# A change to a kernel

A Trainium2 kernel in raw Bass. Each change is traced through the code before it is run; then its result is given, and at the end why.

## The inputs

From the reference program:

~~~python
D_MODEL = 1024
BATCH = 1
SEQ = 256
DEPTH = 2
PLE_DIM = 256
N_NORMS = 6
EPS = 1e-6
D_RNN = 1024
N_RNN_BLOCKS = 16
RNN_BLOCK = D_RNN // N_RNN_BLOCKS
CONV_WIDTH = 4
LRU_C = 8.0
N_DIFF_HEADS = 8
DIFF_HEAD_DIM = 64
DIFF_V_DIM = 2 * DIFF_HEAD_DIM
D_QK = N_DIFF_HEADS * 2 * DIFF_HEAD_DIM
D_ATTN = N_DIFF_HEADS * DIFF_V_DIM
ROPE_THETA = 10000.0
Q_BLOCK = 128
D_FF = 3584
N_EXPERTS = 8
TOP_K = 2
N_DENSE_LAYERS = (DEPTH + 1) // 2
N_MOE_LAYERS = DEPTH // 2
D_IN = 2 * D_RNN + 2 * D_QK + D_ATTN + 2 * D_MODEL
SPLIT_POINTS = (D_RNN, 2 * D_RNN, 2 * D_RNN + D_QK, 2 * D_RNN + 2 * D_QK,
                2 * D_RNN + 2 * D_QK + D_ATTN, 2 * D_RNN + 2 * D_QK + D_ATTN + D_MODEL)
kernel_name = 'hybrid_rglru_diffattn_moe_block'
~~~

The reference program's inputs, by name, type and shape:

~~~text
x: float32 [1, 256, 1024]
p: float32 [2, 1, 256, 256]
positions: int32 [1, 256]
norm_g: float32 [2, 6, 1024]
w_in: float32 [2, 1024, 7168]
conv_w: float32 [2, 4, 1024]
conv_b: float32 [2, 1024]
lru_wa: float32 [2, 16, 64, 64]
lru_ba: float32 [2, 1024]
lru_wx: float32 [2, 16, 64, 64]
lru_bx: float32 [2, 1024]
lru_lam: float32 [2, 1024]
diff_lambda: float32 [2, 4, 64]
subln_g: float32 [2, 128]
w_proj_a: float32 [2, 1024, 1024]
w_proj_b: float32 [2, 1024, 1024]
w_out: float32 [2, 1024, 1024]
ffn_w_gate: float32 [1, 1024, 3584]
ffn_w_up: float32 [1, 1024, 3584]
ffn_w_down: float32 [1, 3584, 1024]
router_w: float32 [1, 1024, 8]
moe_w_gate: float32 [1, 8, 1024, 3584]
moe_w_up: float32 [1, 8, 1024, 3584]
moe_w_down: float32 [1, 8, 3584, 1024]
ple_w_proj: float32 [2, 256, 1024]
ple_w_gate: float32 [2, 1024, 1024]
~~~

## The kernel

This version passes the check below. Parts that the changes do not touch are left out, as marked.

~~~python
import math
from contextlib import ExitStack
import numpy as np
import concourse.bass as bass
from concourse import mybir
ALU = mybir.AluOpType
ACT = mybir.ActivationFunctionType
AX = mybir.AxisListType
F32 = mybir.dt.float32
F32R = mybir.dt.float32r
I32 = mybir.dt.int32
P = 128
D = 1024
SEQ = 256
DEPTH = 2
KT = D // P
BLK = SEQ // P
# ... lines 18 to 25 left out
EXPERTS = 8
NEG = -1e30
TOKENS = P
MAX_EXTRA = 3
MAX_JOBS = EXPERTS + MAX_EXTRA
# ... lines 31 to 33 left out
SPL = 3
MIX = 40
GU = 28
FFN = 42
PP0 = MIX
FFN0 = PP0 + 1
GATE0 = FFN0 + FFN
BASE = (0, GATE0 + 4)
PLEP1 = BASE[1] + MIX
MOE0 = PLEP1 + 1
GROUP = (1, 2, 3, 4, 0, 5, 6)
# ... lines 45 to 50 stand in the diff
                                   lru_bx, lru_lam, diff_lambda, subln_g, w_proj_a, w_proj_b, w_out, ffn_w_gate,
                                   ffn_w_up, ffn_w_down, router_w, moe_w_gate, moe_w_up, moe_w_down, ple_w_proj,
                                   ple_w_gate, inv_freq, out):
    ctx = ExitStack()
    with ctx:
        base0 = 16512
        cursor = [base0]
        def at(name, off, shape, dt=F32):
            return nc.alloc_sbuf_tensor_at(name, shape, dt, offset=off)
# ... lines 60 to 65 left out
        whi = [keep(f"whi{i}", [P, CH], F32R) for i in range(SPL)]
# ... lines 67 to 71 left out
        ONES = keep("ONES", [P, P])
        BEFORE = keep("BEFORE", [P, P])
        IOTA = keep("IOTA", [P, P])
        MASK = keep("MASK", [P, SEQ])
        COS = keep("COS", [P, SEQ])
# ... lines 77 to 83 left out
        RW = keep("RW", [P, KT, EXPERTS])
# ... lines 85 to 89 left out
        RT = keep("RT", [P, 14, BLK, EXPERTS])
# ... lines 91 to 93 left out
        JR = keep("JR", [P, BLK, MAX_JOBS + 1])
# ... lines 95 to 97 left out
        KB = 1024
        end = 229344
        a0 = arena
# ... lines 101 to 116 left out
        SGB = at("SGB", o_gel, [P, KT, SEQ])
# ... lines 118 to 120 left out
        Q = at("Q", o_q, [P, KT, SEQ])
        K = at("K", o_q + 8 * KB, [P, KT, SEQ])
        V = at("V", o_q + 16 * KB, [P, BLK, D])
        o_sga = o_q + 24 * KB
        SGA = at("SGA", o_sga, [P, KT, SEQ])
# ... lines 126 to 140 left out
        GROW = (at("GROW0", o_q, [P, D]), at("GROW1", a0 + 72 * KB, [P, D]), at("GROW2", o_q + 8 * KB, [P, D]),
                at("GROW3", o_q, [P, D]), at("GROW4", a0 + 12 * KB, [P, D]), at("GROW5", o_q + 8 * KB, [P, D]))
        ZG = (at("ZG0", o_q + 4 * KB, [P, D]), at("ZG1", a0 + 76 * KB, [P, D]), at("ZG2", o_q + 12 * KB, [P, D]),
              at("ZG3", o_q + 4 * KB, [P, D]), at("ZG4", a0 + 52 * KB, [P, D]), at("ZG5", o_q + 12 * KB, [P, D]))
        Z = (at("Z0", o_q, [P, BLK, D]), at("Z1", a0 + 16 * KB, [P, BLK, D]))
        HF = at("HF", o_rt, [P, KT, SEQ])
        HROW = at("HROW", o_rt + 8 * KB, [P, D])
        HTOK = at("HTOK", o_gel, [P, BLK, D])
        HTH = at("HTH", a0, [P, BLK, D], F32R)
        HTL = at("HTL", a0 + 8 * KB, [P, BLK, D], F32R)
        XGH = at("XGH", a0 + 16 * KB, [P, KT, TOKENS], F32R)
        XGL = at("XGL", a0 + 20 * KB, [P, KT, TOKENS], F32R)
        ATH = at("ATH", a0 + 24 * KB, [P, FT, TOKENS], F32R)
# ... lines 154 to 160 stand in the diff
        DSEL = at("DSEL", o_m, [P, BLK, TOKENS], F32R)
        DC = at("DC", o_m + 1 * KB, [P, BLK, TOKENS])
        S = at("S", o_m + 2 * KB, [P, SEQ])
        JT = at("JT", o_m + 3 * KB, [P, 2 + 2 * BLK, MAX_EXTRA, EXPERTS])
        MA = at("MA", o_q + 8 * KB, [P, 2, 512])
        Y = at("Y", o_m + 4 * KB, [P, D])
        o_l = o_q + 12 * KB
        LIST = at("LIST", o_l, [P, MAX_JOBS + 1, 2])
        NEXT = at("NEXT", o_l + 128, [P, 1], I32)
        WNOW = at("WNOW", o_l + 160, [P, 1])
        TW = at("TW", o_l + 192, [P, BLK, 2, 2])
# ... lines 172 to 177 stand in the diff
        R1 = at("R1", o_rt + 4 * KB, [98, P])
        R2 = at("R2", o_rt + 5 * KB, [P, P])
        DL = at("DL", o_rt + 6 * KB, [P, DEPTH * 4, HD])
# ... lines 181 to 191 left out
        h_rows = nc.dram_tensor("h_rows", (SEQ, D), F32, kind="Internal").ap()
        y_rows = nc.dram_tensor("y_rows", (SLOTS + 1, D), F32, kind="Internal").ap()
        lists = nc.dram_tensor("lists", (SLOTS + TOKENS, 2), F32, kind="Internal").ap()
        B = [ctx.enter_context(nc.psum_tensor(f"bank{i}", [P, 512], F32)) for i in range(8)]
# ... lines 196 to 200 left out
        s_pe = sem("s_pe")
# ... lines 202 to 268 left out
        s_hf = sem("s_hf")
# ... lines 270 to 282 left out
        r_lg = sem("r_lg")
        r_d = sem("r_d")
        r_e = sem("r_e")
        r_sel = sem("r_sel")
        r_rk = sem("r_rk")
        r_j = sem("r_j")
        r_ht = sem("r_ht")
        r_th = sem("r_th")
        r_tl = sem("r_tl")
        m_s = sem("m_s")
        m_d = sem("m_d")
        m_t0 = sem("m_t0")
        m_g = sem("m_g")
        m_gh = sem("m_gh")
        m_gl = sem("m_gl")
# ... lines 298 to 307 left out
        m_f = sem("m_f")
        m_pass = sem("m_pass")
        m_dc = sem("m_dc")
# ... lines 311 to 313 left out
        m_a = sem("m_a")
# ... lines 315 to 326 left out
        def half(h):
            return slice(512 * h, 512 * h + 512)
# ... lines 329 to 343 left out
        T_BANK = (((4, 6), (5, 7)), ((2, 3), (2, 3)), ((2, 3), (2, 3)), ((6, 7), (6, 7)), ((2, 3), (2, 3)),
# ... lines 345 to 347 left out
        def _(sp):
            def load(b, jobs, src, k):
                if isinstance(jobs, int) and b + FFN * jobs < RAW:
                    pass
                else:
                    sp.wait_ge(s_lo, 2 * (b - RAW + 1) + 2 * FFN * jobs)
                sp.dma_start(raw[b % RAW][:, :].rearrange("p (k n) -> p k n", k=k), src).then_inc(s_w[b % RAW], 16)
            def mixer(layer):
                b = BASE[layer]
                wi = rows(w_in[layer])
                for c in range(28):
                    if layer == 0 and c == 1:
                        sp.wait_ge(s_ld1, 16 * N_LD1)
                    if layer == 0 and c == 2:
# ... lines 362 to 364 left out
                        sp.dma_start(RW[:, :, :], rows(router_w[0])).then_inc(s_ld2, 16)
# ... lines 366 to 386 left out
            for blk in range(BLK):
                sp.dma_start(X[:, blk, :], x[0, P * blk:P * blk + P, :]).then_inc(s_ldx[blk], 16)
# ... lines 389 to 396 left out
            with sp.Fori(0, 2) as it:
                for s in range(2, 8):
                    for n, w in enumerate((gate, up)):
                        b = FFN0 + 2 * s + n
                        sp.wait_ge(s_lo, 2 * (b - RAW + 1) + 24 * it)
                        sp.dma_start(raw[b % RAW][:, :].rearrange("p (k n) -> p k n", k=8),
                                     w[:, :, bass.ds(it * 1536 + 256 * s, 256)]).then_inc(s_w[b % RAW], 16)
# ... lines 404 to 417 left out
            for blk in range(BLK):
                for h in range(2):
                    sp.wait_ge(s_xn, xcount(5, blk, h))
                    sp.dma_start(out[0, P * blk:P * blk + P, half(h)], X[:, blk, half(h)]).then_inc(s_out, 16)
            sp.wait_ge(s_out, 64)
        @block.gpsimd
        def _(pool):
            pool.memset(IDENT[:, :], 0.0).then_inc(s_pool, 1)
            pool.memset(SWAP[:, :], 0.0).then_inc(s_pool, 1)
            pool.memset(ONES[:, :], 1.0).then_inc(s_pool, 1)
            pool.memset(BEFORE[:, :], 1.0).then_inc(s_pool, 1)
# ... lines 429 to 431 left out
            pool.memset(JR[:, :, EXPERTS:], -1.0).then_inc(s_pool, 1)
            pool.memset(JC[:, :, EXPERTS:], 0.0).then_inc(s_pool, 1)
# ... lines 434 to 455 left out
            def gain_row(dst, layer, n, s):
                pool.dma_start(dst[:, :], norm_g[layer, n:n + 1].partition_broadcast(P)[:, 0, :]).then_inc(s, 16)
# ... lines 458 to 461 left out
            pool.wait_ge(s_pe, 2 * (FFN0 + FFN))
            gain_row(GROW[2], 0, 5, s_g)
            pool.wait_ge(s_pe, 2 * (GATE0 + 2))
# ... lines 465 to 478 left out
            pool.dma_start(y_rows[TOKENS * (EXPERTS - 1):SLOTS, :].rearrange("(j s) d -> s j d", s=TOKENS),
                           Y[:, :].unsqueeze(1).to_broadcast([P, MAX_EXTRA + 1, D])).then_inc(m_yd, 16)
            pool.dma_start(y_rows[SLOTS:SLOTS + 1, :], Y[0:1, :]).then_inc(m_yd, 16)
# ... lines 482 to 494 left out
            jobs = pool.value_load(JINFO[0:1, 0:1], min_val=EXPERTS, max_val=MAX_JOBS)
            with pool.Fori(0, jobs - 1) as j:
                pool.wait_ge(m_nx, j + 1)
                pool.wait_ge(m_gl, 2 * j + 2)
                pool.sem_inc(m_pass, 1)
                pool.indirect_dma_start(XROW[:, :], None, h_rows[:, :],
                                        bass.IndirectOffsetOnAxis(ap=NEXT[:, 0:1], axis=0)).then_inc(m_x, 16)
                pool.wait_ge(m_y, 2 * j + 4)
                pool.sem_inc(m_pass, 1)
                pool.dma_start(y_rows[bass.ds(TOKENS * j, TOKENS), :], Y[:, :]).then_inc(m_yd, 16)
            pool.wait_ge(m_nx, jobs)
            pool.wait_ge(m_gl, 2 * jobs)
            pool.sem_inc(m_pass, 1)
            pool.indirect_dma_start(XROW[:, :], None, h_rows[:, :],
                                    bass.IndirectOffsetOnAxis(ap=NEXT[:, 0:1], axis=0)).then_inc(m_x, 16)
# ... lines 510 to 518 stand in the diff
        @block.scalar
        def _(act):
            chain = [0]
            def link(ins):
                chain[0] += 1
                ins.then_inc(s_ac, 1)
                act.wait_ge(s_ac, chain[0])
            for s, n in ((m_s, 2), (m_y, 2)):
                act.sem_inc(s, n)
            def load(dst, src, s):
                act.dma_start(dst, src).then_inc(s, 16)
# ... lines 530 to 538 left out
            def hi(b, jobs=0):
                act.wait_ge(s_w[b % RAW], 16 * (b // RAW + 1) + 16 * (FFN // RAW) * jobs)
                for e in range(2):
                    if not (isinstance(jobs, int) and b + FFN * jobs < SPL):
                        act.wait_ge(s_pe, 2 * (b - SPL) + e + 1 + 2 * FFN * jobs)
                    r = slice(HC * e, HC * e + HC)
                    nc.scalar.activation(whi[b % SPL][:, r], raw[b % RAW][:, r], ACT.Copy).then_inc(s_hi, 1)
# ... lines 546 to 554 left out
            def square_z(n, b, h):
                if n in (0, 3):
                    if b == 0:
                        act.wait_ge(s_z, (1 if n == 0 else 8) + h)
                    else:
                        act.wait_ge(s_pe, 2 * (BASE[n // 3] + 36 + 2 * h + 2))
                    square(B[Z_BANK[b][h]][:, :], ssz(b, h), s_zq)
                elif n == 1:
                    if (b, h) == (1, 1):
                        act.wait_ge(s_pe, 2 * (FFN0 + FFN))
# ... lines 565 to 570 left out
            def root_z(n, b):
                act.wait_ge(s_zb, 2 * n + b + 1)
                act.wait_ge(s_zq, zcount(n, b, 1))
                nc.scalar.activation(stat(DZ, b), ssz(b, 1), ACT.Sqrt, bias=stat(BZ, b),
                                     scale=1.0 / D).then_inc(s_zs, 1)
# ... lines 576 to 582 left out
            def root_x(m, b):
                act.wait_ge(s_xb, 2 * m + b + 1)
                act.wait_ge(s_xq, 4 * m + 2 * b + 2)
                nc.scalar.activation(stat(DX, b), ssx(b, 1), ACT.Sqrt, bias=stat(BX, b),
                                     scale=1.0 / D).then_inc(s_xs, 1)
            def gained(m, b, h, dst, s):
                layer, n = m // 3, 2 * (m % 3)
                act.wait_ge(s_tp, tcount(m, b, h))
                bank = B[T_BANK[m][b][h]]
# ... lines 592 to 605 left out
            nc.scalar.activation(COS[:, :], TT[:, 1, :], ACT.Sin).then_inc(s_r1, 1)
# ... lines 607 to 633 left out
            def gate_functions(layer, j):
                for t in (2 * j, 2 * j + 1):
                    act.wait_ge(s_gt, KT * layer + t + 1)
                    bank = B[3 if t % 2 == 0 else 7]
# ... lines 638 to 644 left out
            def mixer(layer):
                b = BASE[layer]
                for c in range(MIX - 4):
# ... lines 648 to 697 left out
                    if 21 <= c < 29:
                        i = c - 21
                        dst = pair(SGA, i) if i < 4 else pair(SGB, i - 4)
                        act.wait_ge(s_evd, evd(layer, c - 1))
                        nc.scalar.activation(dst, dst, ACT.Tanh, scale=0.5).then_inc(s_tg, 1)
# ... lines 703 to 739 left out
            def embed(layer, b, h):
                if (b, h) == (1, 1):
                    act.wait_ge(s_pe, 2 * ((PP0, PLEP1)[layer] + 1))
                else:
                    act.wait_ge(s_pz, 3 * layer + 2 * b + h + 1)
                nc.scalar.activation(PP[layer][:, b, half(h)], B[PP_BANK[b][h]][:, :], ACT.Copy).then_inc(s_pp, 1)
            def gate(layer, jobs, b, h):
# ... lines 747 to 749 left out
                else:
                    act.wait_ge(s_pe, 2 * ((MOE0 if layer else GATE0) + 2 * h + 2) + 2 * FFN * jobs)
# ... lines 752 to 779 left out
            def dense(s, b, it):
                for n in range(2):
                    nb = b + n + SPL
                    act.wait_ge(s_w[nb % RAW], 16 * (nb // RAW + 1) + 32 * it)
                    for e in range(2):
                        act.wait_ge(s_pe, 2 * (b + n) + e + 1 + 24 * it)
                        r = slice(HC * e, HC * e + HC)
                        nc.scalar.activation(whi[nb % SPL][:, r], raw[nb % RAW][:, r], ACT.Copy).then_inc(s_hi, 1)
# ... lines 788 to 860 left out
            gained(4, 1, 0, HF, s_hf)
            gained(4, 1, 1, HF, s_hf)
# ... lines 863 to 868 left out
            hi(MOE0 + 1)
            for n in range(4):
                if n == 3:
                    act.wait_ge(r_d, 1)
                    nc.scalar.activation(SM[:, 52:54], SM[:, 50:52], ACT.Exp).then_inc(r_e, 1)
                act.wait_ge(r_ht, n + 1)
# ... lines 875 to 881 stand in the diff
            act.wait_ge(m_hd, 32)
            act.wait_ge(r_j, 1)
            jobs = act.value_load(JINFO[0:1, 0:1], min_val=EXPERTS, max_val=MAX_JOBS)
            with act.Fori(0, jobs) as j:
                nc.scalar.activation(JUNK[:, :], EPSC[:, :], ACT.Silu)
                for c in range(FFN):
                    if c == FFN - 1:
                        act.wait_ge(s_pe, 2 * (MOE0 + FFN) + 2 * FFN * j)
                        act.wait_ge(m_yd, 16 * j + 32)
                        act.wait_ge(m_nx, j + 1)
                        for h in range(2):
                            nc.scalar.activation(Y[:, half(h)], B[4 + h][:, :], ACT.Copy,
                                                 scale=WNOW[:, 0:1]).then_inc(m_y, 1)
                    hi(MOE0 + c + SPL, j)
# ... lines 896 to 904 left out
                    if c in TURN_X:
                        u = TURN_X.index(c)
                        act.wait_ge(m_g, 2 * j + u + 1)
                        nc.scalar.activation(XGH[:, 4 * u:4 * u + 4, :],
                                             B[7][:, :].rearrange("p (t s) -> p t s", t=4), ACT.Copy).then_inc(m_gh, 1)
# ... lines 910 to 940 left out
        def _(dve):
# ... lines 942 to 946 left out
            def link(ins):
                dve.wait_ge(s_dc, mark(ins))
# ... lines 949 to 953 left out
            def lo(b, jobs=0):
                for e in range(2):
                    lo_half(b, e, jobs)
            def lo_half(b, e, jobs=0):
                dve.wait_ge(s_hi, 2 * b + e + 1 + 2 * FFN * jobs)
# ... lines 959 to 966 left out
            def rest(m, b, h):
                layer, n = m // 3, 2 * (m % 3)
                dve.wait_ge(s_hh, hcount(m, b, h))
                bank = B[T_BANK[m][b][h]]
# ... lines 971 to 976 left out
            def bias_z(n, b):
                dve.wait_ge(s_zq, zcount(n, b, 0))
                v.tensor_scalar(stat(BZ, b), ssz(b, 0), 1.0 / D, EPS, ALU.mult, ALU.add).then_inc(s_zb, 1)
            def bias_x(m, b):
                dve.wait_ge(s_xq, 4 * m + 2 * b + 1)
                v.tensor_scalar(stat(BX, b), ssx(b, 0), 1.0 / D, EPS, ALU.mult, ALU.add).then_inc(s_xb, 1)
# ... lines 983 to 1000 left out
            def add_z(n, b):
                dve.wait_ge(s_zs, 2 * n + b + 1)
                link(v.reciprocal(stat(RZ, b), stat(DZ, b)))
                for h in range(2):
                    dve.wait_ge(s_dc, last_g[h])
                    v.scalar_tensor_tensor(out=X[:, b, half(h)], in0=ZG[n][:, half(h)], scalar=stat(RZ, b),
                                           in1=X[:, b, half(h)], op0=ALU.mult, op1=ALU.add).then_inc(s_xn, 1)
# ... lines 1008 to 1051 left out
            def rotate(layer, i):
                n = 8 * layer + i
                dst = pair(Q, i) if i < 4 else pair(K, i - 4)
# ... lines 1055 to 1058 left out
                v.tensor_tensor(dst, dst, QS[:, :, :], ALU.add).then_inc(s_qr, 1)
# ... lines 1060 to 1188 left out
            def embedded(layer, b, h):
# ... lines 1190 to 1193 left out
                v.tensor_tensor(z, z, PP[layer][:, b, half(h)], ALU.mult).then_inc(s_zp, 1)
# ... lines 1195 to 1333 left out
            bias_z(3, 1)
            lo(PLEP1)
# ... lines 1336 to 1338 left out
            lo(MOE0)
            gain_z(3, 1, 1)
            add_z(3, 1)
            def tokens(b):
                for h in range(2):
                    v.scalar_tensor_tensor(out=HTOK[:, b, half(h)], in0=X[:, b, half(h)], scalar=stat(RC, b),
                                           in1=HROW[:, half(h)], op0=ALU.mult, op1=ALU.mult).then_inc(r_ht, 1)
            dve.wait_ge(s_gh, 16)
            for b in range(BLK):
                bias_x(4, b)
# ... lines 1349 to 1354 stand in the diff
                return RT[:, n, :, 0:1]
            def wide(n):
                return RT[:, n, :, 0:1].to_broadcast([P, BLK, EXPERTS])
            desc = SM[:, 120:136].rearrange("p (b e) -> p b e", b=BLK)
            for b in range(BLK):
                v.tensor_scalar(desc[:, b, :], IOTA[:, 0:EXPERTS], -1.0, float(EXPERTS), ALU.mult, ALU.add)
            LG, KEY, O1, O2, M1, M2, K1, W1, W2, SEL, COMB, RK, CNT, TMP = range(14)
            dve.wait_ge(r_lg, 1)
            link(v.tensor_copy(rt(LG), B[6][:, 0:2 * EXPERTS].rearrange("p (b e) -> p b e", b=BLK)))
            for one, top in ((O1, M1), (O2, M2)):
                link(v.tensor_reduce(rt1(top), rt(LG), AX.X, ALU.max))
                link(v.tensor_tensor(rt(KEY), rt(LG), wide(top), ALU.is_equal))
                link(v.tensor_tensor(rt(KEY), rt(KEY), desc, ALU.mult))
                link(v.tensor_reduce(rt1(K1), rt(KEY), AX.X, ALU.max))
# ... lines 1369 to 1375 stand in the diff
                dve.wait_ge(r_th, n + 1)
                r = (slice(None), n // 2, half(n % 2))
                v.tensor_tensor(HTL[r[0], r[1], r[2]], HTOK[r[0], r[1], r[2]], HTH[r[0], r[1], r[2]].bitcast(F32),
                                ALU.subtract).then_inc(r_tl, 1)
            for n in range(3):
# ... lines 1381 to 1387 stand in the diff
                    ins = v.tensor_scalar(DSEL[:, b, :], IOTA[:, :], JR[:, b, col], None, ALU.is_equal)
                ins.then_inc(sem_, 1)
            selection(slice(0, 1), m_d)
# ... lines 1391 to 1396 left out
            v.tensor_tensor(rt(COMB), rt(O1), wide(W1), ALU.mult)
            link(v.tensor_tensor(rt(TMP), rt(O2), wide(W2), ALU.mult))
            link(v.tensor_tensor(rt(COMB), rt(COMB), rt(TMP), ALU.add))
            v.tensor_copy(JC[:, :, 0:EXPERTS], rt(COMB))
            over, count, zero = RT[:, CNT, 0, :], RT[:, CNT, 1, :], RT[:, TMP, 0, :]
# ... lines 1402 to 1408 left out
            v.tensor_scalar(SM[:, 140:141], count[:, EXPERTS - 1:EXPERTS], float(EXPERTS), None, ALU.add)
            for e in range(MAX_EXTRA):
                ins = v.tensor_scalar(mine[:, e, :], count, e + 1.0, None, ALU.is_equal)
            link(ins)
            link(v.tensor_tensor(mine, mine, each(over), ALU.mult))
            v.tensor_tensor(index, mine, each(IOTA[:, 0:EXPERTS]), ALU.mult)
            for b in range(BLK):
                v.scalar_tensor_tensor(out=slots[:, b], in0=each(JR[:, b, 0:EXPERTS]), scalar=-float(TOKENS), in1=mine,
                                       op0=ALU.add, op1=ALU.mult)
                ins = v.tensor_tensor(weights[:, b], mine, each(RT[:, COMB, b, :]), ALU.mult)
            link(ins)
            v.tensor_reduce(SM[:, 141:141 + MAX_EXTRA], index, AX.X, ALU.add)
            v.tensor_reduce(JR[:, :, EXPERTS:EXPERTS + MAX_EXTRA], slots, AX.X, ALU.add)
# ... lines 1422 to 1428 stand in the diff
                both = [P, BLK, EXPERTS]
                over_row, row, first, second = (PLACE[:, n] for n in range(4))
                shift = PLACE[:, 4, 0, :]
                expert = IOTA[:, 0:EXPERTS]
                dve.wait_ge(m_no, 3)
                v.tensor_scalar(over_row, JR[:, :, 0:EXPERTS], float(TOKENS), None, ALU.is_ge)
# ... lines 1435 to 1437 left out
                link(v.tensor_scalar(shift, shift, float(TOKENS), float((EXPERTS - 2) * TOKENS), ALU.mult, ALU.add))
                link(v.tensor_tensor(row, over_row, shift.unsqueeze(1).to_broadcast(both), ALU.mult))
                link(v.tensor_tensor(row, row, JR[:, :, 0:EXPERTS], ALU.add))
                link(v.scalar_tensor_tensor(out=row, in0=expert.unsqueeze(1).to_broadcast(both), scalar=float(TOKENS),
                                            in1=row, op0=ALU.mult, op1=ALU.add))
                v.tensor_tensor(first, row, rt(O1), ALU.mult)
                link(v.tensor_tensor(second, row, rt(O2), ALU.mult))
# ... lines 1445 to 1448 left out
                v.tensor_copy(RI[:, 0, :, :], full)
                late, rest_ = PLACE[:, 0, :, 0:2], PLACE[:, 0, :, 2:4]
                v.tensor_scalar(late, full, SM[:, 136:137], None, ALU.is_ge)
                link(v.tensor_scalar(rest_, full, -1.0, float(SLOTS), ALU.mult, ALU.add))
                link(v.tensor_tensor(late, late, rest_, ALU.mult))
# ... lines 1454 to 1469 stand in the diff
                        dve.wait_ge(m_ll, 16)
                        v.tensor_copy(WNOW[:, :], LIST[:, bass.ds(j, 1), 1])
                        v.tensor_copy(NEXT[:, :], LIST[:, bass.ds(j + 1, 1), 0]).then_inc(m_nx, 1)
# ... lines 1473 to 1477 left out
                    if c in TURN_X:
                        u = TURN_X.index(c)
# ... lines 1480 to 1504 stand in the diff
            combined(3)
            gain_z(4, 1, 0)
            bias_z(4, 1)
            gain_z(4, 1, 1)
# ... lines 1509 to 1514 stand in the diff
            rest(5, 1, 1)
            bias_x(5, 1)
# ... lines 1517 to 1519 left out
            bias_z(5, 0)
            lo(MOE0 + 3, jobs)
            embedded(1, 1, 0)
            bias_z(5, 1)
# ... lines 1524 to 1531 left out
        def _(pe):
            mm = nc.tensor.matmul
# ... lines 1534 to 1543 left out
            def split(b, e, jobs=0, turns=0):
                pe.wait_ge(s_lo, 2 * b + e + 1 + 2 * FFN * jobs + 24 * turns)
            def chunk8(b, x, bank, ready=None, jobs=0, turns=0):
                for k in range(KT):
# ... lines 1548 to 1555 left out
                    if k % 4 == 3:
                        ins.then_inc(s_pe, 1)
            def chunk8_first(b, m, bank, jobs=0):
                out = [B[bank][:, SEQ * t:SEQ * t + SEQ] for t in range(2)]
                for k in range(KT):
# ... lines 1561 to 1564 left out
                    for t in range(2):
                        cols = slice(256 * k + P * t, 256 * k + P * t + P)
                        mm(out[t], whi[b % SPL][:, cols], HH[:, k, :], start=k == 0 and t == 0, stop=False,
                           skip_group_check=True)
                        mm(out[t], wlo[b % SPL][:, cols], HH[:, k, :], start=False, stop=False, skip_group_check=True)
                for k in range(KT):
                    if k % 4 == 0:
                        pe.wait_ge(s_hl, hcount(m, 1, k // 4))
                    for t in range(2):
                        cols = slice(256 * k + P * t, 256 * k + P * t + P)
                        ins = mm(out[t], whi[b % SPL][:, cols], HL[:, k, :], start=False, stop=k == KT - 1,
                                 skip_group_check=True)
                    if k % 4 == 3:
                        ins.then_inc(s_pe, 1)
            def chunk8v(b, x, bank):
                for k in range(KT):
# ... lines 1581 to 1586 left out
                    if k % 4 == 3:
                        ins.then_inc(s_pe, 1)
            def tokens8(b, x, blk, k0, bank, release, ready=None, jobs=0, middle=None):
                for k in range(4):
# ... lines 1591 to 1596 left out
                    if release and k % 2 == 1:
                        ins.then_inc(s_pe, 1)
# ... lines 1599 to 1601 left out
            def tokens8_first(b, m, blk, h, bank, release, jobs, middle=None):
                x = slice(P * blk, P * blk + P)
                pe.wait_ge(s_hh, hcount(m, blk, h))
                for k in range(4):
                    if k % 2 == 0:
                        split(b, k // 2, jobs)
                    mm(B[bank][:, :], HH[:, 4 * h + k, x], whi[b % SPL][:, half(k)], start=k + h == 0, stop=False,
                       skip_group_check=True)
                    mm(B[bank][:, :], HH[:, 4 * h + k, x], wlo[b % SPL][:, half(k)], start=False, stop=False,
                       skip_group_check=True)
                    if middle and k == 1:
                        middle()
                pe.wait_ge(s_hl, hcount(m, blk, h))
                for k in range(4):
                    ins = mm(B[bank][:, :], HL[:, 4 * h + k, x], whi[b % SPL][:, half(k)], start=False,
                             stop=h == 1 and k == 3, skip_group_check=True)
                    if release and k % 2 == 1:
                        ins.then_inc(s_pe, 1)
                return ins
            def turn_x(m, b, h, free=None):
                if m:
                    pe.wait_ge(s_xn, xcount(m - 1, b, h))
                else:
                    pe.wait_ge(s_ldx[b], 16)
                if m in (1, 2, 3, 5) and b == 1:
                    pe.wait_ge(s_hl, hcount(m, 0, h))
                if m == 4 and b == 1:
                    pe.wait_ge(s_hf, h + 1)
                for i in range(4):
                    t = 4 * h + i
# ... lines 1632 to 1637 stand in the diff
                    ins = nc.tensor.transpose(B[bank][:, P * b:P * b + P], stat(RC, b).to_broadcast([P, P]),
                                              IDENT[:, :])
                ins.then_inc(s_rt, 1)
            pe.wait_ge(s_pool, 15)
            for h in range(2):
                for b in range(BLK):
                    turn_x(0, b, h)
# ... lines 1645 to 1655 left out
            def gate_products(layer, t):
# ... lines 1657 to 1663 left out
                bank = B[3 if t % 2 == 0 else 7]
# ... lines 1665 to 1668 left out
            def swap(layer, i):
# ... lines 1670 to 1673 left out
                mm(B[6][:, :], SWAP[:, :], QT[:, i % 2, :, :], start=True, stop=True).then_inc(s_qs, 1)
# ... lines 1675 to 1696 left out
            def values(layer, h):
# ... lines 1698 to 1705 left out
                mm(B[7][:, P:SEQ], V[:, 1, c], WT[:, h % 2, SEQ:SEQ + P], start=False, stop=True,
                   skip_group_check=True).then_inc(s_o, 1)
            def head_square(layer, h):
# ... lines 1709 to 1712 left out
                mm(B[3][:, 0:SEQ], ONES[:, :], OSQ[:, h % 2, :], start=True, stop=True).then_inc(s_om, 1)
            def mixer(layer):
                b = BASE[layer]
                for c in range(MIX - 4):
# ... lines 1717 to 1721 left out
                    bank = c % 3
# ... lines 1723 to 1753 left out
            def merge_out(layer):
# ... lines 1755 to 1759 left out
                tokens8(b + 1, y, 1, 4, Z_BANK[1][0], True)
                tokens8(b + 2, y, 0, 0, Z_BANK[0][1], False)
                tokens8(b + 3, y, 0, 4, Z_BANK[0][1], False).then_inc(s_z, 1)
# ... lines 1763 to 1768 stand in the diff
                for blk in range(BLK):
                    for h in range(2):
                        last = (blk, h) == (1, 1)
                        for k in range(PKT):
                            split(b, k)
                            ins = three(B[PP_BANK[blk][h]][:, :], wslot(b), (PHI, PLO),
                                        (A, slice(D * k + 512 * h, D * k + 512 * h + 512)),
                                        (A, k, slice(P * blk, P * blk + P)), False, k == 0, k == PKT - 1)
                            if last:
                                ins.then_inc(s_pe, 1)
                        if not last:
# ... lines 1780 to 1787 stand in the diff
                tokens8_first(b + 1, m, 0, 1, PP_BANK[0][0], False, jobs, lambda: turn_x(m, 1, 0)).then_inc(s_z, 1)
                turn_x(m, 1, 1)
                tokens8_first(b, m, 1, 0, PP_BANK[1][0], True, jobs)
# ... lines 1791 to 1794 left out
                tokens8(b + 3, (HH, HL), 1, 4, PP_BANK[1][1], True, None, jobs,
                        None if layer else lambda: turn_x(3, 0, 0))
# ... lines 1797 to 1824 left out
            for d in range(12):
                pe.wait_ge(f_l, d + 1)
                for k in range(2):
                    for blk in range(BLK):
                        for h in range(2):
                            ins = down(d, k, blk, h)
                    ins.then_inc(s_pe, 1)
            pe.wait_ge(f_l, 14)
            for blk in range(BLK):
                for h in range(2):
                    for d in (12, 13):
                        for k in range(2):
                            ins = down(d, k, blk, h)
                            if (blk, h) == (1, 1):
                                ins.then_inc(s_pe, 1)
                    if (blk, h) != (1, 1):
                        ins.then_inc(s_z, 1)
                    if (blk, h) == (1, 0):
                        turn_x(2, 0, 0)
# ... lines 1844 to 1870 stand in the diff
                    t = 4 * (u % 2) + i
                    for b in range(BLK):
                        ins = mm(B[bank][:, P * i:P * i + P], src[:, b, P * t:P * t + P], DSEL[:, b, :],
                                 start=b == 0, stop=b == BLK - 1)
                ins.then_inc(m_t0, 1)
            def scatter(i, bank):
# ... lines 1877 to 1887 stand in the diff
            pe.wait_ge(s_pp, 8)
            pe.wait_ge(r_j, 1)
            jobs = pe.value_load(JINFO[0:1, 0:1], min_val=EXPERTS, max_val=MAX_JOBS)
# ... lines 1891 to 1899 stand in the diff
                        if part % 2 == 0:
                            pe.wait_ge(m_a if part else m_s, 7 * j + (f + 1 if f else 2))
                        for k in range(4):
# ... lines 1903 to 1905 left out
                            ins = three(B[bank][:, :], wslot(b), (XGH, XGL), (A, slice(512 * k, 512 * k + 512)),
                                        (A, kt, A), False, kt == 0, kt == KT - 1)
                            if k % 2 == 1:
                                ins.then_inc(s_pe, 1)
                    else:
# ... lines 1911 to 1915 left out
                        for k in range(2):
# ... lines 1917 to 1921 left out
                            ins.then_inc(s_pe, 1)
# ... lines 1923 to 1930 left out
                    if c in TURN_X:
                        u = TURN_X.index(c)
                        if u == 0:
                            pe.wait_ge(m_x, 16 * j + 16)
                        pe.wait_ge(m_gl, 2 * j + 2 + u)
                        for i in range(4):
# ... lines 1937 to 1943 stand in the diff
            ins.then_inc(m_dt, 1)
            pe.wait_ge(m_sr, 1)
            for i in range(4):
# ... lines 1947 to 1954 stand in the diff
        'moe_w_gate', 'moe_w_up', 'moe_w_down', 'ple_w_proj', 'ple_w_gate']
def kernel(**inputs):
    import numpy as _np
# ... lines 1958 to 1968 left out
    args.append(nc.dram_tensor("out_0_dram", (1, SEQ, D), F32, kind="ExternalOutput").ap())
# ... lines 1970 to 1972 left out
~~~

## The check

Each version is built for the chip and then run in the instruction-level simulator with its race detector on. The run must end, and the outputs must be finite and agree with the reference within bounds. A version can fail by a data race, a semaphore race, a deadlock, NaN or inf, wrong values, a read of memory that it has not written, or a refusal by the build. The simulator fills memory that was never written with NaN and refuses most reads of bytes that still belong to an earlier tile.

## Change 1, to the kernel above

~~~diff
--- before.py
+++ after.py
@@ -45,6 +45,7 @@
 N_LD0, N_LD1, N_LD2 = 2, 7, 3
 TURN_X = (31, 34)
 LISTED = 8
+LATE = 38
 SLOTS = MAX_JOBS * TOKENS
 assert FFN % RAW == 0 and FFN % SPL == 0
 def bass_hybrid_rglru_diffattn_moe(nc, x, p, positions, norm_g, w_in, conv_w, conv_b, lru_wa, lru_ba, lru_wx,
@@ -154,7 +155,6 @@
         ATL = at("ATL", a0 + 38 * KB, [P, FT, TOKENS], F32R)
         o_m = a0 + 52 * KB
         FACC = at("FACC", o_q, [P, BLK, D])
-        FTWO = at("FTWO", a0, [P, BLK, D])
         XROW = at("XROW", a0 + 8 * KB, [P, D])
         o_m = o_sga
         MS = at("MS", a0 + 52 * KB, [P, 2, 512])
@@ -172,6 +172,9 @@
         ROWF = at("ROWF", o_l + 224, [P, 2, BLK, 2])
         RI = at("RI", o_l + 256, [P, 2, BLK, 2], I32)
         NONE = at("NONE", o_l + 288, [P, MAX_JOBS + 1, 2])
+        SELR = at("SELR", o_l + 896, [P, BLK, EXPERTS], F32R)
+        BEFR = at("BEFR", o_l + 1024, [P, P], F32R)
+        ONER = at("ONER", o_l + 1536, [P, P], F32R)
         PLACE = at("PLACE", o_l + 512, [P, 5, BLK, EXPERTS])
         assert a0 + 56 * KB <= o_q
         PT = at("PT", o_rt, [P, DEPTH * BLK, PLE])
@@ -510,9 +513,13 @@
             pool.wait_ge(m_yd, 16 * jobs + 16)
             pool.sem_inc(m_pass, 1)
             for b in range(BLK):
-                for c, dst in enumerate((FACC, FTWO)):
-                    pool.indirect_dma_start(dst[:, b, :], None, y_rows[:, :],
-                                            bass.IndirectOffsetOnAxis(ap=RI[:, 1, b, c:c + 1], axis=0)).then_inc(m_f, 16)
+                pool.indirect_dma_start(FACC[:, b, :], None, y_rows[:, :],
+                                        bass.IndirectOffsetOnAxis(ap=RI[:, 1, b, 0:1], axis=0)).then_inc(m_f, 16)
+            pool.wait_ge(m_f, 32)
+            for b in range(BLK):
+                pool.indirect_dma_start(FACC[:, b, :], None, y_rows[:, :],
+                                        bass.IndirectOffsetOnAxis(ap=RI[:, 1, b, 1:2], axis=0),
+                                        compute_op=ALU.add).then_inc(m_f, 16)
             gain_row(GROW[4], 1, 3, s_g)
             pool.wait_ge(s_zp, 8)
             gain_row(GROW[5], 1, 5, s_g)
@@ -875,7 +882,7 @@
                 nc.scalar.activation(HTH[:, n // 2, half(n % 2)], HTOK[:, n // 2, half(n % 2)],
                                      ACT.Copy).then_inc(r_th, 1)
             for u in range(2):
-                act.wait_ge(m_t0, u + 1)
+                act.wait_ge(m_t0, 2 * u + 1)
                 nc.scalar.activation(XGH[:, 4 * u:4 * u + 4, :], B[G_BANK[u]][:, :].rearrange("p (t s) -> p t s", t=4),
                                      ACT.Copy).then_inc(m_gh, 1)
             hi(MOE0 + 2)
@@ -1349,6 +1356,8 @@
                 inverse_x(4, b)
                 dve.wait_ge(s_rc, 9 + b)
                 tokens(b)
+            v.tensor_copy(BEFR[:, :], BEFORE[:, :])
+            v.tensor_copy(ONER[:, :], ONES[:, :])
             def rt(n):
                 return RT[:, n, :, :]
             def rt1(n):
@@ -1369,7 +1378,7 @@
                 link(v.tensor_tensor(rt(one), rt(KEY), wide(K1), ALU.is_equal))
                 link(v.scalar_tensor_tensor(out=rt(LG), in0=rt(one), scalar=-3e38, in1=rt(LG), op0=ALU.mult,
                                             op1=ALU.add))
-            v.tensor_tensor(rt(SEL), rt(O1), rt(O2), ALU.add).then_inc(r_sel, 1)
+            v.tensor_tensor(SELR[:, :, :], rt(O1), rt(O2), ALU.add).then_inc(r_sel, 1)
             link(v.tensor_tensor(SM[:, 50:52].rearrange("p (b e) -> p b e", b=BLK), rt1(M2), rt1(M1), ALU.subtract))
             v.tensor_tensor(SM[:, 50:52], SM[:, 50:52], STAT[:, 8 + 2 * RC:10 + 2 * RC], ALU.mult).then_inc(r_d, 1)
             def tokens_rest(n):
@@ -1381,7 +1390,7 @@
                 tokens_rest(n)
             dve.wait_ge(r_rk, 1)
             link(v.scalar_tensor_tensor(out=rt(RK), in0=B[6][:, 0:16].rearrange("p (b e) -> p b e", b=BLK),
-                                        scalar=1.0, in1=rt(SEL), op0=ALU.add, op1=ALU.mult))
+                                        scalar=1.0, in1=SELR[:, :, :].bitcast(F32), op0=ALU.add, op1=ALU.mult))
             link(v.tensor_scalar(JR[:, :, 0:EXPERTS], rt(RK), -1.0, None, ALU.add))
             def selection(col, sem_):
                 for b in range(BLK):
@@ -1422,7 +1431,7 @@
             link(v.tensor_reduce(JC[:, :, EXPERTS:EXPERTS + MAX_EXTRA], weights, AX.X, ALU.add))
             v.tensor_copy(JINFO[:, :], SM[:, 140:144]).then_inc(r_j, 1)
             for u in range(2):
-                dve.wait_ge(m_t0, 2 + u + 1)
+                dve.wait_ge(m_t0, 2 * u + 2)
                 v.tensor_copy(XGL[:, 4 * u:4 * u + 4, :],
                               B[G_BANK[2 + u]][:, :].rearrange("p (t s) -> p t s", t=4)).then_inc(m_gl, 1)
             def places():
@@ -1454,16 +1463,20 @@
                 link(v.tensor_tensor(kept, full, late, ALU.add))
                 v.tensor_copy(RI[:, 1, :, :], kept).then_inc(m_rows, 1)
             lo(MOE0 + 1)
-            lo(MOE0 + 2)
             places()
             dve.wait_ge(r_j, 1)
             jobs = dve.value_load(JINFO[0:1, 0:1], min_val=EXPERTS, max_val=MAX_JOBS)
             with dve.Fori(0, jobs) as j:
                 for c in range(FFN):
-                    lo(MOE0 + c + SPL, j)
+                    lo(MOE0 + c + SPL - 1, j)
+                    if c == LATE:
+                        for b in range(BLK):
+                            ins = v.tensor_scalar(DC[:, b, :], IOTA[:, :], JR[:, b, bass.ds(j, 1)], None, ALU.is_equal)
+                        ins.then_inc(m_dc, 1)
                     if c < GU and c % 4 == 3:
                         f = c // 4
                         dve.wait_ge(m_s, 7 * j + f + 3)
+                        dve.wait_ge(s_pe, 2 * (MOE0 + c + 1) + 2 * FFN * j)
                         v.tensor_tensor(MA[:, f % 2, :], MS[:, f % 2, :], B[2 * (f % 2) + 1][:, :],
                                         ALU.mult).then_inc(m_a, 1)
                     if c == LISTED:
@@ -1480,25 +1493,17 @@
                         dve.wait_ge(m_gh, 2 * j + 2 + u + 1)
                         v.tensor_tensor(XGL[:, 4 * u:4 * u + 4, :], B[7][:, :].rearrange("p (t s) -> p t s", t=4),
                                         XGH[:, 4 * u:4 * u + 4, :].bitcast(F32), ALU.subtract).then_inc(m_gl, 1)
-            for b in range(BLK):
-                ins = v.tensor_scalar(DC[:, b, :], IOTA[:, :], JR[:, b, bass.ds(jobs - 1, 1)], None, ALU.is_equal)
-            ins.then_inc(m_dc, 1)
-            dve.wait_ge(m_f, 64)
-            for b in range(BLK):
-                for h in range(2):
-                    f = FACC[:, b, half(h)]
-                    ins = v.tensor_tensor(f, f, FTWO[:, b, half(h)], ALU.add)
-            link(ins)
             dve.wait_ge(m_dt, 1)
             v.tensor_copy(S[:, :], B[7][:, 0:SEQ]).then_inc(m_sr, 1)
             def combined(i):
                 dve.wait_ge(m_p, i + 1)
                 f = FACC[:, i // 2, half(i % 2)]
                 v.tensor_tensor(f, f, B[i][:, :], ALU.add).then_inc(s_zp, 1)
+            dve.wait_ge(m_f, 64)
             combined(0)
             combined(1)
+            bias_z(4, 0)
             gain_z(4, 0, 0)
-            bias_z(4, 0)
             gain_z(4, 0, 1)
             combined(2)
             add_z(4, 0)
@@ -1509,6 +1514,7 @@
             rest(5, 0, 0)
             add_z(4, 1)
             rest(5, 0, 1)
+            lo(MOE0 + 2, jobs)
             bias_x(5, 0)
             inverse_x(5, 0)
             rest(5, 1, 0)
@@ -1632,6 +1638,9 @@
                     ins = nc.tensor.transpose(B[T_BANK[m][b][h]][:, P * i:P * i + P], X[:, b, P * t:P * t + P],
                                               IDENT[:, :])
                 ins.then_inc(s_tp, 1)
+            def idle_work(bank, n):
+                for _ in range(n):
+                    mm(B[bank][:, 0:SEQ], ONES[:, :], COS[:, :], start=True, stop=True)
             def inverse_row(m, bank):
                 pe.wait_ge(s_rc, 2 * m + 2)
                 for b in range(BLK):
@@ -1763,6 +1772,14 @@
                 tokens8(b + 2, y, 1, 0, Z_BANK[1][1], True)
                 turn_x(m, 0, 0)
                 tokens8(b + 3, y, 1, 4, Z_BANK[1][1], True, middle=lambda: turn_x(m, 0, 1))
+            def logits(b):
+                for k in range(KT):
+                    if k % 4 == 0:
+                        pe.wait_ge(s_hf, 2 * b + k // 4 + 1)
+                    ins = mm(B[6][:, EXPERTS * b:EXPERTS * b + EXPERTS], HF[:, k, P * b:P * b + P], RW[:, k, :],
+                             start=k == 0 and b == 0, stop=k == KT - 1, skip_group_check=True)
+                if b:
+                    ins.then_inc(r_lg, 1)
             def embed(layer):
                 b = (PP0, PLEP1)[layer]
                 pe.wait_ge(s_pl, layer + 1)
@@ -1780,8 +1797,11 @@
                             ins.then_inc(s_pz, 1)
                         if (blk, h) == (0, 1):
                             turn_x(3 * layer + 1, 1, 0)
-                        if (blk, h) == (1, 0):
-                            turn_x(3 * layer + 1, 1, 1)
+                            if layer:
+                                logits(0)
+                                turn_x(4, 1, 1)
+                        if (blk, h, layer) == (1, 0, 0):
+                            turn_x(1, 1, 1)
             def embed_gates(b, jobs, layer):
                 m = 3 * layer + 2
                 tokens8_first(b, m, 0, 0, PP_BANK[0][0], False, jobs)
@@ -1844,27 +1864,24 @@
                         turn_x(2, 0, 1)
             embed_gates(GATE0, 0, 0)
             turn_x(3, 0, 1)
+            idle_work(2, 8)
             turn_x(3, 1, 0)
             turn_x(3, 1, 1)
             mixer(1)
             merge_out(1)
             embed(1)
-            for b in range(BLK):
-                for k in range(KT):
-                    if k % 4 == 0:
-                        pe.wait_ge(s_hf, 2 * b + k // 4 + 1)
-                    ins = mm(B[6][:, EXPERTS * b:EXPERTS * b + EXPERTS], HF[:, k, P * b:P * b + P], RW[:, k, :],
-                             start=k == 0 and b == 0, stop=k == KT - 1, skip_group_check=True)
-            ins.then_inc(r_lg, 1)
+            logits(1)
             def ranks():
                 pe.wait_ge(r_sel, 1)
-                sel = (RT[:, 9, 0, :], RT[:, 9, 1, :])
-                mm(B[6][:, 0:8], BEFORE[:, :], sel[0], start=True, stop=True)
-                mm(B[6][:, 8:16], ONES[:, :], sel[0], start=True, stop=False)
-                mm(B[6][:, 8:16], BEFORE[:, :], sel[1], start=False, stop=True)
-                mm(B[6][:, 16:24], ONES[:, :], sel[0], start=True, stop=False)
-                mm(B[6][:, 16:24], ONES[:, :], sel[1], start=False, stop=True).then_inc(r_rk, 1)
+                sel = (SELR[:, 0, :], SELR[:, 1, :])
+                mm(B[6][:, 0:8], BEFR[:, :], sel[0], start=True, stop=True)
+                mm(B[6][:, 8:16], ONER[:, :], sel[0], start=True, stop=False)
+                mm(B[6][:, 8:16], BEFR[:, :], sel[1], start=False, stop=True)
+                mm(B[6][:, 16:24], ONER[:, :], sel[0], start=True, stop=False)
+                mm(B[6][:, 16:24], ONER[:, :], sel[1], start=False, stop=True).then_inc(r_rk, 1)
+            idle_work(7, 5)
             ranks()
+            idle_work(7, 3)
             def gather(u, bank=7):
                 src = HTH if u < 2 else HTL
                 for i in range(4):
@@ -1877,11 +1894,11 @@
                 mm(B[bank][:, :], S[:, P * (i // 2):P * (i // 2) + P], Y[:, half(i % 2)], start=True,
                    stop=True).then_inc(m_p, 1)
             pe.wait_ge(m_d, 1)
-            for u in range(4):
-                if u == 0:
-                    pe.wait_ge(r_th, 4)
-                if u == 1:
-                    pe.wait_ge(r_tl, 4)
+            for u in (0, 2, 1, 3):
+                if u < 2:
+                    pe.wait_ge(r_th, 3 + u)
+                else:
+                    pe.wait_ge(r_tl, 1 + u)
                 if u == 3:
                     pe.wait_ge(m_gh, 1)
                 gather(u, G_BANK[u])
@@ -1891,9 +1908,9 @@
             with pe.Fori(0, jobs) as j:
                 for c in range(FFN):
                     b = MOE0 + c
-                    if c == 0:
-                        pe.wait_ge(m_gh, 2 * j + 2)
-                        pe.wait_ge(m_gl, 2 * j + 2)
+                    if c < 2:
+                        pe.wait_ge(m_gh, 2 * j + 1 + c)
+                        pe.wait_ge(m_gl, 2 * j + 1 + c)
                     if c < GU:
                         f, part = c // 4, c % 4
                         bank = 2 * (f % 2) + part // 2
@@ -1937,7 +1954,7 @@
                             t = 4 * u + i
                             ins = nc.tensor.transpose(B[7][:, P * i:P * i + P], XROW[:, P * t:P * t + P], IDENT[:, :])
                         ins.then_inc(m_g, 1)
-            pe.wait_ge(m_dc, 1)
+            pe.wait_ge(m_dc, jobs)
             pe.wait_ge(m_gl, 2 * jobs + 2)
             for t in range(BLK):
                 ins = nc.tensor.transpose(B[7][:, P * t:P * t + P], DC[:, t, :], IDENT[:, :])
@@ -1947,8 +1964,10 @@
                 if i < 2:
                     pe.wait_ge(m_y, 2 * jobs + 1 + i)
                 scatter(i, i)
+            idle_work(7, 3)
             turn_x(5, 0, 0)
             turn_x(5, 0, 1)
+            idle_work(5, 2)
             embed_gates(MOE0, jobs, 1)
 _INS = ['x', 'p', 'positions', 'norm_g', 'w_in', 'conv_w', 'conv_b', 'lru_wa', 'lru_ba', 'lru_wx', 'lru_bx', 'lru_lam',
         'diff_lambda', 'subln_g', 'w_proj_a', 'w_proj_b', 'w_out', 'ffn_w_gate', 'ffn_w_up', 'ffn_w_down', 'router_w',
~~~

### Trace

1. Hunks, in diff order.
- `LATE = 38`: a chunk index.
- `FTWO` removed. `SELR`, `BEFR`, `ONER` (F32R) added at o_l+896, +1024, +1536.
- Pool: two plain gathers to `FACC`, wait m_f 32, two accumulating gathers.
- ACT: m_t0 wait becomes 1, 3.
- DVE: copies into `BEFR`/`ONER`; selection into `SELR`; `RK` reads `SELR`; m_t0 waits 2, 4.
- DVE loop: `lo` lead drops from 3 to 2, `DC` at c=38, new s_pe wait; the tail loses the `DC` and `FTWO` work, `bias_z(4, 0)` moves up, `lo(MOE0 + 2, jobs)` is added.
- PE: `idle_work` on banks 2, 7, 5; `logits` split, with `logits(0)` moved into `embed(1)` and `turn_x(4,1,1)` moved earlier in it; ranks in F32R; gather order 0,2,1,3; c<2 waits; m_dc >= jobs.

2. New space. `NONE` ends at 288+96=384, `PLACE` spans 512..832, `SELR` 896..960, `BEFR` 1024..1536, `ONER` 1536..2048. These are disjoint. The region is o_q+12KB..14KB; `MA` ends at o_q+12KB and `FACC` at o_q+8KB. `K` and `ZG5` alias it. `K` was read in attention, long before add_z(3,1) that precedes the copies. `ZG5` is written after layer 1's last chain begins, when ranks are over. Lines 126 to 140 are left out, so other aliases cannot be listed.

3. Who writes the rank operands? DVE copies `BEFR` and `ONER`, runs linked operations, writes `SELR` with `.then_inc(r_sel, 1)`; PE waits r_sel 1. The linked waits behind the copies put them before r_sel. Values are 0 and 1, exact in the reduced format. The five products keep their columns and flags: each start follows a finished group in bank 6. `RK` reads `SELR` after r_rk, which PE raises after reading it. Printed uses of `rt(SEL)` are all replaced.

4. Gather order. u=0 makes m_t0 1, u=2 makes 2, u=1 makes 3, u=3 makes 4. ACT's XGH halves wait 1 and 3; DVE's XGL halves wait 2 and 4. Right. Operands: u=0 reads columns 0..511 of both blocks, n=0 and 2, so r_th 3; u=1 needs n=3, r_th 4; u=2 waits r_tl 3, u=3 r_tl 4. All match. u=3 still waits m_gh 1, the evacuation of u=0. `G_BANK` is left out.

5. Loop entry. c=0 multiplies kt 0..3, written by m_gh/m_gl number 2j+1; c=1 needs 2j+2. Before the loop each counter reaches 2, trip 0 adds 3 and 4, so trip 1's c=0 waits 3. Correct. Could c=0 write bank 0 while a second gather half sits there? Gathers are issued before `pe.wait_ge(s_pp, 8)`, and chunks in bank 0 after it; a gather bank of 0 cannot be confirmed or excluded by a printed line. In later trips bank 7 holds the turned rows, so bank 0 is untouched.

6. `lo` lead. Prologue: MOE0, +1. Trip 0, c=0 makes +2, c=41 makes +43, which is the next trip's +1. The next trip's c=0 makes +2. After the last trip, +2 is missing and `lo(MOE0 + 2, jobs)` supplies it before `lo(MOE0 + 3, jobs)`. Its `hi` was done by ACT at c=41, and its slot's last reader is chunk 41. PE needs it only after b and b+1 in `embed_gates`, and DVE reaches it after rest(5,0,1), whose turns come before those matmuls. No cycle.

7. What did the old lead order? `lo(c+3)` implied that chunk c was finished, which covered DVE's read of bank 2*(f%2)+1. Now only c-1 is implied. For f=0, c=3, j=0 the new wait is 2*(MOE0+4), the end of chunk 3. Middle: f=3, c=15 gives 2*(MOE0+16)+84j. Last: c=27. PE reaches chunk c with `lo(c)` made at DVE step c-2, and its m_a wait at part 2 asks only for f-2, so the wait likely resolves.

8. Other losers of that implication. WNOW at c=8: s_hi of chunk 10 means ACT is at c=7 of trip j, past its Y copy of trip j-1. NEXT: the preceding gather finished before PE passed m_x. XGL at c=31: chunk 30 is done, readers ended at 27. Raw slots: RAW is 6 (12 chunks give 32), so load b needs `lo(b-6)`, well behind. ACT at c=41 waits for PE chunk 41, whose `lo` is at DVE c=39. No deadlock.

9. `DC`. Each trip writes it with column j and adds one to m_dc; after `jobs` trips it holds column jobs-1, and PE waits m_dc >= jobs. With 8 jobs the eighth increment is the last write. No reader exists inside the loop, and DC (o_m+1KB..2KB) touches neither DSEL nor S.

10. `FACC`. The plain gathers bring m_f to 32 only when both are complete, since each full increment means all data has landed. An accumulating DMA reads its destination and writes later, with nothing holding the bytes, per the Trainium skill's DMA page; the wait at 32 closes that. The two adds hit different blocks. Accumulate is issued from GpSimd, the engine that supports it. DVE's m_f 64 stands before `combined(0)`. The removed `link(ins)` belonged to the removed add.

11. `bias_z(4, 0)` before `gain_z`: its wait concerns ACT's square, which depends on `combined(0)`, not on the gain. It closes.

12. `logits(0)` inside `embed(1)`. It follows `turn_x(4,1,0)`, which waits for add_z(3,1), issued after gain_z(3,1,1); any Z reader of bank 6 is done. Could groups (1,0) or (1,1) overwrite bank 6 before logits(1)? In layer 0, turn_x(3,0,0) writes bank 6 during the PP_BANK[1][1] group, so the passing code does not make that bank 6; for PP_BANK[1][0] the bank table is left out. logits(1) has no start, and its columns' bits were cleared by logits(0). Waits s_hf 1, 2 then 3, 4 match. turn_x(4,1,1) waits s_hf 2 before reusing bank 3. ACT's order between gained(4,0,1) and embed(1,1,0) is left out; only an odd order would cycle.

13. Idle products use 256 columns of fp32 `ONES` and `COS`, both kept and written early. Bank 2: T_BANK[2]'s readers are done by the s_hl waits in embed_gates. Bank 7 before ranks: s_hf 4 follows the Z reads. Bank 7 in the tail: m_sr 1 precedes. Bank 5: scatter(1) waited m_y 2*jobs+2. T_BANK[5] is on a left-out line, so whether idle bank 5 spares turn_x(5,0,1) is not printed; its b=0 and b=1 banks coincide by the s_hl wait.

14. Weighing. No certain fault follows from the printed lines. The riskiest new access is DVE's bank read under the shorter `lo` lead, closed by the added `s_pe` wait; next is the accumulating gather, closed by m_f 32. Residual risk lies in the unseen bank tables. The forecast is a pass.

Verdict before the run: it passes the check (chance of passing: 80 in 100).

### Result

The version passed the check. It also gave the right result on a Trainium2 chip.

## Why change 1 passed

A near version failed with a data race:

~~~text
PsumBankConflict: PSUM bank conflict (core 0): DVE READ(bank1) and the earlier PE WRITE(bank1) both use PSUM bank 1, partitions 0-31, and nothing orders them: the earlier instruction is PE instruction #5893 and engine DVE is only synchronized with PE instructions through #5881.
Prior Instruction I-12233 :  PE Matmult out=[dt.float32@bank1_set:[[512, 128], [1, 512]]] in=[dt.float32r@whi2_57_set+1536:[[2048, 128], [1, 512]], dt.float32r@XGL_141_set+896:[[1024, 128], [1, 128]]] start_tensor_calc=False stop_tensor_calc=True tile_size=(128, 128) tile_position=(0, 0)  update:S[s_pe]++1
[cut]
~~~

From that version to this one:

~~~diff
--- before.py
+++ after.py
@@ -1477,4 +1477,5 @@
                         f = c // 4
                         dve.wait_ge(m_s, 7 * j + f + 3)
+                        dve.wait_ge(s_pe, 2 * (MOE0 + c + 1) + 2 * FFN * j)
                         v.tensor_tensor(MA[:, f % 2, :], MS[:, f % 2, :], B[2 * (f % 2) + 1][:, :],
                                         ALU.mult).then_inc(m_a, 1)
~~~

The place easiest to break is the up-projection read in `v.tensor_tensor(MA[:, f % 2, :], ...)`. The wait `m_s` counts ACT's output in `MS`; by bank numbers it can cover the gate bank only, while `B[2 * (f % 2) + 1]` is filled by parts 2 and 3. In the passing kernel before the change, `lo(MOE0 + c + SPL, j)` supplied the rest. It waits for `s_hi` of chunk c+3, and `hi` makes that only after `s_pe` shows chunk c finished. With `SPL - 1` the chain reaches chunk c-1 only.

The near version lacks the added `dve.wait_ge(s_pe, 2 * (MOE0 + c + 1) + 2 * FFN * j)`, and its message fits that gap. The matmul writes bank 1, reads `XGL` at 896 = 7*128 (kt = 7) and `whi` at 1536 = 3*512 (k = 3), and has stop set: the end of a part-3 chunk for even f. DVE was ordered through #5881, 12 instructions short of #5893. Four k of `three`, if that is three matmuls each, make 12, one whole chunk. The message as shown does not print the DVE instruction; the repair points to it, since its one added line stands directly before this `tensor_tensor` and the version with it passed.

The deciding rule, that two engines may not touch one PSUM bank and quadrant unordered, is in the message and the Trainium skill's PSUM page.

The trace in hindsight. The forecast was right. Step 7 decided it: it found that the shorter lead implies chunk c-1 only and closed the gap with the new `s_pe` wait, whose value 2*(MOE0+4) for c = 3 recounts. No step fails in its conclusion, but step 2's list of aliases misses the printed `ZG2`, also at `o_q + 12 * KB`, which belongs to layer 0.

Step 7's "asks only for f-2" also needs a preset of `m_a` that stands on no printed line, and it is inexact at f = 0: there the value is 7*j + 2, which with a preset of 2 asks for all seven of the previous trip, still earlier work. Left-out lines also carried step 2 (further aliases), step 5 (`G_BANK`), step 11 (ACT's square), step 12 (PP_BANK[1][0], ACT's order) and step 13 (`T_BANK[5]` and idle bank 5). The passing check settles these doubts for the simulated run. The chip run shows a right result there, but does not separately prove each ordering.

To carry over. When a software-pipeline lead is shortened, as from `SPL` to `SPL - 1`, recount which producer chunk the old wait chain implied, and check that every PSUM read that relied on it has its own wait on that chunk's completion.
